# A change to a kernel

A Trainium2 kernel in raw Bass. Each change is traced through the code before it is run; then its result is given, and at the end why.

## The inputs

From the reference program:

~~~python
D_MODEL = 1024
BATCH = 1
SEQ = 256
DEPTH = 2
N_HEADS = 16
HEAD_DIM = D_MODEL // N_HEADS
N_MIXERS = 2
GRID_W = 64
NA_ROWS = 8
NA_COLS = 16
DIL_GROUPS = ((128, 1), (512, 4), (2048, 16))
N_GROUPS = len(DIL_GROUPS)
BAND_BLOCK = 128
D_FF = -(-8 * D_MODEL // (3 * 256)) * 256
RMS_EPS = 1e-6
NEG_INF = -1e30
N_A_LAYERS = (DEPTH + 1) // 2
N_B_LAYERS = DEPTH // 2
DEPTH_2 = 1
CTX_LEN = 256
N_MOD = 6
ADA_SCALE = 0.5
LN_EPS = 1e-5
DN_ALPHA = (2 * DEPTH_2) ** 0.25
DN_BETA = (8 * DEPTH_2) ** -0.25
SSD_HEADS = 8
SSD_HEAD_DIM = 64
SSD_INNER = SSD_HEADS * SSD_HEAD_DIM
SSD_GROUPS = 2
SSD_STATE = 128
SSD_CONV = 3
SSD_CHUNK = 128
SSD_XBC = SSD_INNER + 2 * SSD_GROUPS * SSD_STATE
RWKV_HEADS = 4
RWKV_HEAD_DIM = 64
RWKV_WIDTH = RWKV_HEADS * RWKV_HEAD_DIM
RWKV_DECAY_LORA = 64
RWKV_ICLR_LORA = 64
RWKV_GATE_LORA = 128
RWKV_COLS = 3 * RWKV_WIDTH + 2 * RWKV_DECAY_LORA + 2 * RWKV_ICLR_LORA + RWKV_GATE_LORA
RWKV_LNX_EPS = 64e-5
GLA_HEADS = 4
GLA_KEY_DIM = 32
def setup_inputs(seed=0):
    out = dict(first_inputs(seed))
    for name, value in second_inputs(seed + 1).items():
        if name != "x":
            out[name + "_2"] = value
    return out
def setup_inputs(seed=0):
    import zlib
    import numpy as np
    out = dict(_drawn_inputs(seed))
    spreads = {}
    factors = {'ctx_2': 16.051,
     'c_ctx_2': 5.481,
     'ada_b_2': 2.754,
     'ssd_conv_b_2': 56.67,
     'ssd_dt_bias_2': 37.24,
     'ssd_a_log_2': 30.752,
     'ssd_d_2': 170.854,
     'ssd_norm_w_2': 45.488,
     'rwkv_mu_2': 3.347,
     'rwkv_w0_2': 11.426,
     'rwkv_w2_2': 58.982,
     'rwkv_a0_2': 8.0,
     'rwkv_a2_2': 7.732,
     'rwkv_kk_2': 200.0,
     'rwkv_ka_2': 6.956,
     'rwkv_rk_2': 5.953,
     'rwkv_lnx_w_2': 200.0,
     'rwkv_lnx_b_2': 200.0,
     'gla_gu_2': 17.46,
     'gla_gb_2': 24.003,
     'gla_norm_w_2': 200.0,
     'ln2_b_2': 2.804}
    for name, (base, spread) in spreads.items():
        noise = np.random.default_rng([zlib.crc32(name.encode()), seed]).standard_normal(out[name].shape)
        drawn = base * np.exp(spread * noise) if base else spread * noise
        out[name] = jnp.asarray(drawn.astype(out[name].dtype))
    for name, factor in factors.items():
        out[name] = (out[name] * factor).astype(out[name].dtype)
    return out
~~~

## The kernel

This version passes the check below. Parts that the changes do not touch are left out, as marked.

~~~python
from contextlib import ExitStack
import numpy as np
import concourse.bass as bass
from concourse import mybir
F32 = mybir.dt.float32
F32R = mybir.dt.float32r
I32 = mybir.dt.int32
ALU = mybir.AluOpType
ACT = mybir.ActivationFunctionType
X = mybir.AxisListType.X
P = 128
D = 1024
KC = D // P
SEQ = 256
CTX = 256
NT = SEQ // P
# ... lines 17 to 19 left out
HD = 64
GRID_W = 64
GRID_H = SEQ // GRID_W
NA_COLS = 16
RPB_R, RPB_C = 15, 31
GROUPS = 3
# ... lines 26 to 35 left out
TOP_K = 8
# ... lines 37 to 94 left out
    for j in range(shifts, 9):
        order.append(("shift", j))
    return order
SECOND_USE = {
# ... lines 99 to 111 stand in the diff
    p = np.arange(P)[:, None]
    i = np.arange(P)[None, :]
    f = {}
    f["ident"] = (p == i)
# ... lines 116 to 183 left out
    start = np.clip(c - NA_COLS // 2, 0, GRID_W - NA_COLS)
    k = np.arange(GRID_W)[None, :]
    win = np.where((k >= start) & (k < start + NA_COLS), 0.0, -1e30).astype(np.float32)
    return names, {"cst": np.concatenate(parts, 1), "lev_masks": masks, "tri_masks": fm, "rk_masks": blocks,
                   "neg_dist": nd.reshape(P, -1), "na_window": win}
def program(nc, d, out, names):
    ctx = ExitStack()
    sems = {}
    def S(name):
        name = SECOND_USE.get(name, (name, 0))[0]
        if name not in sems:
            sems[name] = ctx.enter_context(nc.semaphore(name))
        return sems[name]
    def at(name, n):
        return S(name), SECOND_USE.get(name, (name, 0))[1] + n
# ... lines 199 to 201 left out
    psum = ctx.enter_context(nc.psum_tensor("psum", [P, 8, 512], F32))
    top = [0]
    high = [0]
    def alloc(*shape, dt=F32):
        n = int(np.prod(shape))
        a = mem[:, top[0]:top[0] + n]
        top[0] += -(-n // 8) * 8
        high[0] = max(high[0], top[0])
        assert top[0] <= MEM, (top[0], shape)
        if dt is not F32:
            a = a.bitcast(dt)
        names_ = "abcd"[:len(shape)]
        if len(shape) > 1:
            a = a.rearrange(f"p ({' '.join(names_)}) -> p {' '.join(names_)}",
                            **{k: v for k, v in zip(names_[1:], shape[1:])})
        return a
    def bc(ap, axis, n):
        a = ap.unsqueeze(axis)
        shape = list(a.shape)
        shape[axis] = n
        return a.to_broadcast(shape)
    def bank(b, n=512, off=0):
        return psum[:, b, off:off + n]
# ... lines 225 to 228 left out
    cst = alloc(sum(n for _, n in names.values()))
    x_tok = alloc(NT, D)
    def C(name):
        o, n = names[name]
        return cst[:, o:o + n]
# ... lines 234 to 240 left out
    gain_b = alloc(D)
# ... lines 242 to 251 left out
    HI = 3
    split_at = MEM - KC * SEQ - HI * SLOT - 4 * SEQ
# ... lines 254 to 258 left out
    oT = xn.rearrange("p t c -> p (t c)").rearrange("p (c s) -> p c s", c=KC)
    w_hi_f, w_hi = zip(*(both(f"w_hi{q}", split_at + KC * SEQ + q * SLOT, 1, SLOT) for q in range(HI)))
    w_lo = [both(f"w_lo{q}", ring_at + q * SLOT, 1, SLOT)[1] for q in range(SLOTS)]
    hid_hi_f, hid_hi = both("hid_hi", hid_at, 2, 2 * SEQ)
    hid_lo = both("hid_lo", split_at + KC * SEQ + HI * SLOT, 2, 2 * SEQ)[1]
    def hi_lo(n, c, w):
        return [r[:, 0, 0:c * w].rearrange("p (c w) -> p c w", c=c) for r in (w_hi[n % HI], w_lo[n % SLOTS])]
    def split_product(pe, out, lhs, rhs, start, stop, **kw):
        for k, (a, b) in enumerate(((0, 0), (0, 1), (1, 0))):
# ... lines 268 to 297 left out
    def hi_act(act, n, i=None):
        load_no = 16 * (n // SLOTS + 1)
        act.wait_ge(S(f"slot_loaded{n % SLOTS}"), load_no if i is None else 16 * i + load_no)
        used = n - HI + 1
        if used > 0:
            act.wait_ge(S("item_used"), used if i is None else 6 * i + used)
        act.activation(w_hi[n % HI][:, 0, :], ring[:, n % SLOTS, :], ACT.Copy).then_inc(S("w_hi"), 1)
    def lo_dve(dve, n, i=None):
        no = split_no(n)
        dve.wait_ge(S("w_hi"), no if i is None else 6 * i + no)
        dve.tensor_tensor(w_lo[n % SLOTS][:, 0, :], ring[:, n % SLOTS, :], w_hi_f[n % HI][:, 0, :], ALU.subtract
                          ).then_inc(S("w_split"), 1)
# ... lines 310 to 318 left out
    def ctx_root_act(act):
        act.wait_ge(S("norm_var"), 1)
        act.activation(stat[:, 1, 0:NT], stat[:, 0, 0:2 * NT].rearrange("p (t s) -> p t s", s=2)[:, :, 1],
                       ACT.Sqrt, bias=ln_eps, scale=1.0).then_inc(S("norm_root"), 1)
# ... lines 323 to 341 left out
    def ctx_out_act(act):
# ... lines 343 to 345 left out
        for q in range(4):
            act.wait_ge(S("norm_turned"), 4 * k + q + 1)
            for c in (2 * q, 2 * q + 1):
                act.activation(uT[:, c, 0:CTX], bank(q, CTX, (c % 2) * CTX), ACT.Identity, scale=modT[:, 1, 1, c:c + 1],
                               bias=modT[:, 0, 1, c:c + 1]).then_inc(S("norm_T"), 1)
# ... lines 351 to 377 left out
    def rms_root_act(act):
        k = norm_n["act"]
        for t in range(NT):
            if k:
                act.wait_ge(S("x_added"), NT * (k - 1) + t + 1)
            else:
                act.wait_ge(S("x_in"), 16)
# ... lines 385 to 393 left out
    def rms_hi_act(act, gain, first, turned=False):
        k = norm_n["act"]
        norm_n["act"] += 1
        for q in range(4):
            act.wait_ge(S("norm_turned"), 4 * k + q + 1)
            for c in (2 * q, 2 * q + 1):
                o, i = x_hi[:, c, :], turned_bank(first, c)
                if turned:
                    o, i = residues(o), by_residue(i)
                act.activation(o, i, ACT.Copy, scale=gain[:, c:c + 1]).then_inc(S("norm_T"), 1)
# ... lines 404 to 410 left out
    def rms_lo_dve(dve, gain, first, turned=False):
        k = norm_n["dve"]
        norm_n["dve"] += 1
        for c in range(KC):
            dve.wait_ge(S("norm_T"), KC * k + c + 1)
            o, i, hi = x_lo[:, c, :], turned_bank(first, c), x_hi_f[:, c, :]
            if turned:
# ... lines 418 to 432 left out
    def turn_pe(pe, rows, done):
        for q in range(4):
# ... lines 435 to 438 left out
            ins.then_inc(S(done), 1)
# ... lines 440 to 455 left out
    def residual_act(act, item_count):
# ... lines 457 to 459 left out
        for t in range(NT):
# ... lines 461 to 465 left out
            act.activation(stat[:, 1, t:t + 1], stat[:, 0, t:t + 1], ACT.Sqrt, bias=rms_eps, scale=1.0 / D
                           ).then_inc(S("post_root"), 1)
    def residual_dve(dve):
        k = res_n["dve"]
        res_n["dve"] += 1
        dve.wait_ge(S("gain_b"), 16 * (k + 1))
        for t in range(NT):
            dve.wait_ge(S("post_root"), NT * k + t + 1)
            link(dve, "dve", dve.reciprocal(stat[:, 3, t:t + 1], stat[:, 1, t:t + 1]))
            link(dve, "dve", dve.scalar_tensor_tensor(xn[:, t, :], banks(4 + 2 * t, 2), stat[:, 3, t:t + 1], gain_b,
                                                      ALU.mult, ALU.mult))
            dve.tensor_tensor(x_tok[:, t, :], x_tok[:, t, :], xn[:, t, :], ALU.add).then_inc(S("x_added"), 1)
    def experts_sp(sp, n, up, down):
# ... lines 479 to 485 left out
        with sp.Fori(1, (n - 1) // 2) as i:
            for j in range(2):
                srcs = list(up(2 * i + 1 + j)) + [down(2 * i + j)]
                for m, w in enumerate(srcs):
# ... lines 490 to 564 left out
    def experts_dve(dve, tag, n, base, beside=None, late=None):
        eb = EX_BASE[tag]
        cb = {"ff0": 0, "ff1": 2 * N_FF}[tag]
        def lo(m, i):
            lo_dve(dve, base + m, i)
        def one(e, used, parity):
            dve.wait_ge(S("ex_silu"), e + (eb + 1))
            done = 2 * e + cb
            dve.wait_ge(S("item_used"), used)
            dve.tensor_tensor(gate_act, gate_act, bank(1), ALU.mult).then_inc(S("ex_chain"), 1)
            dve.wait_ge(S("ex_chain"), done + 1)
            dve.tensor_copy(hid_hi[:, parity, :], gate_act).then_inc(S("ex_chain"), 1)
            dve.wait_ge(S("ex_chain"), done + 2)
# ... lines 578 to 592 left out
                if beside and not last:
                    for m in range(2):
                        beside(dve, i, 2 * j + m)
        pairs = (n - 1) // 2
# ... lines 597 to 606 stand in the diff
    na_inv = alloc(2 * HEADS)
    na_window = gate_act[:, 0:GRID_W]
    assert top[0] <= split_at
    top[0] = base_top
# ... lines 611 to 623 left out
    NA_QKV = 0
    NA_WO = 12
    FF0 = 16
    DIL_QKV = FF0 + 3 * N_FF
    DIL_WO = DIL_QKV + 12 * GROUPS
    FF1 = DIL_WO + 4
# ... lines 630 to 639 stand in the diff
        def product(m, half, w):
            o = bank(6 + m % 2, SEQ, half * SEQ)
            hs = slice(half * P, (half + 1) * P)
            for c in range(KC):
                if m + half == 0:
                    x_part(pe, "na", c)
                if NA_ITEMS[m][1] < 2:
                    lhs, rhs = [a[:, c, hs] for a in w], (x_hi[:, c, :], x_lo[:, c, :])
                else:
                    lhs, rhs = (x_hi[:, c, hs], x_lo[:, c, hs]), [a[:, c, :] for a in w]
                ins = split_product(pe, o, lhs, rhs, c == 0, c == KC - 1)
# ... lines 651 to 658 stand in the diff
                r = slice(HD * x, HD * x + HD)
                ins = pe.matmul(bank(2 * (q % 2) + x, SEQ), qT[r, 2 * hb + hp, t * P:(t + 1) * P],
                                kT[r, 2 * hb + hp, :], start=True, stop=True)
            ins.then_inc(S("na_scores"), 1)
        def turn(q):
            pe.wait_ge(*at("na_scaled", q + 1))
            if q:
                pe.wait_ge(*at("na_pT", q))
            for x in range(2):
# ... lines 668 to 684 stand in the diff
            if m < len(NA_ITEMS):
                if half == 0:
                    w = take_split(pe, KC, 256)
                    if m >= 2:
                        pe.wait_ge(S(f"qkv_moved{m % 2}"), m // 2)
# ... lines 690 to 699 stand in the diff
    def na_move(eng, m):
        hb, kind = NA_ITEMS[m]
        eng.wait_ge(S("item_used"), NA_QKV + m + 1)
        src = bank(6 + m % 2).rearrange("p (a b) -> p a b", a=2)
        if kind == 2:
            return v_tok[:, :, 256 * hb:256 * hb + 256], src, 1.0
        return (qT, kT)[kind][:, 2 * hb:2 * hb + 2, :], src, (HD ** -0.5, 1.0)[kind]
    def na_act(act):
        def exp(q):
            act.wait_ge(*at("na_max", q + 1))
            if q >= 2:
                act.wait_ge(*at("na_turned", q - 1))
            for x in range(2):
# ... lines 713 to 738 stand in the diff
            dve.wait_ge(S("na_bias_ready"), hb + 1)
            dve.wait_ge(*at("na_scores", q + 1))
            if q >= 2:
                dve.wait_ge(*at("na_exp", 2 * q - 2))
            dve.tensor_tensor(na_s[:, q % 2], psum[:, b:b + 2, 0:SEQ],
                              na_bias[:, h:h + 2, 2 - 2 * t:6 - 2 * t, :].rearrange("p h a b -> p h (a b)"), ALU.add
                              ).then_inc(S("na_biased"), 1)
            dve.wait_ge(*at("na_biased", q + 1))
            dve.tensor_reduce(na_max[:, 2 * q:2 * q + 2], na_s[:, q % 2], X, ALU.max, negate=True
                              ).then_inc(S("na_max"), 1)
# ... lines 749 to 754 left out
            ins.then_inc(S("na_scaled"), 1)
        for s in NA_SLOTS:
            m, half = divmod(s, 2)
            if half == 1 and m < len(NA_ITEMS) and m % 2 == 1:
# ... lines 759 to 778 stand in the diff
    def dil_item(hb, g, kind):
        return 9 * hb + (2 * g + kind if kind < 2 else 6 + g)
    def dil_pe(pe):
        def product(n, half, w):
# ... lines 783 to 805 left out
        def scores(q):
            hb, hp, t = heads2(q)
            moved(pe, 12 + dil_item(hb, GROUPS - 1, 0))
            moved(pe, 12 + dil_item(hb, GROUPS - 1, 1))
# ... lines 810 to 812 left out
            for x in range(2):
                r = slice(HD * x, HD * x + HD)
                pe.matmul(bank(2 * (q % 2) + x, SEQ), qt[r, 0, hp, t * P:(t + 1) * P], kt[r, 0, hp, :], start=True, stop=True)
            for k in range(2):
                for y in range(2):
                    for x in range(2):
# ... lines 819 to 821 left out
                        ins = pe.matmul(psum[HD * o:HD * o + HD, 2 * (q % 2) + x, SEQ + HD * k:SEQ + HD * k + HD],
                                        qt[r, g, hp, own], kt[r, g, hp, own], start=True, stop=True)
            ins.then_inc(S("dil_scores"), 1)
        def turn(q, x):
            u = 2 * q + x
            pe.wait_ge(*at("dil_scaled", u + 1))
            if q:
                pe.wait_ge(*at("dil_pT", u - 1))
                if x:
                    pe.wait_ge(*at("dil_o", q))
# ... lines 832 to 834 left out
        def values(q):
            hb, hp, t = heads2(q)
            pe.wait_ge(*at("dil_pT", 2 * q + 2))
            moved(pe, 12 + dil_item(hb, GROUPS - 1, 2))
            v = dil_v[hb % 2]
            for j in range(4):
                for x in range(2):
                    e = slice(2 * HD * hp + HD * x, 2 * HD * hp + HD * x + HD)
                    if j < 2:
                        cols_, lhs = slice(0, P), v[:, 0, j, e]
                        rhs = dil_pT[:, x, j * P:(j + 1) * P]
                    else:
                        cols_, lhs = slice(HD * (j - 2), HD * (j - 1)), v[:, j - 1, t, e]
                        rhs = dil_pT[:, x, SEQ + HD * (j - 2):SEQ + HD * (j - 1)]
                    ins = pe.matmul(psum[HD * x:HD * x + HD, 5, DIL_W + cols_.start:DIL_W + cols_.stop], lhs, rhs,
                                    start=j == 0, stop=j >= 2, skip_group_check=True)
            ins.then_inc(S("dil_pv"), 1)
        for s in SLOTS2:
# ... lines 853 to 860 left out
            for q in range(PAIRS2):
# ... lines 862 to 865 left out
                elif s == START[q] + 6:
                    values(q)
# ... lines 868 to 870 left out
        hb, g, kind = DIL_ITEMS[n]
# ... lines 872 to 888 left out
    def dil_act(act):
        def exp(q, x):
# ... lines 891 to 894 left out
            act.activation(dil_p[:, x, :], dil_s[:, x, :], ACT.Exp, bias=dil_max[:, u:u + 1],
                           accum_out=dil_sum[:, u:u + 1]).then_inc(S("dil_exp"), 1)
        def turned(q, x):
            act.wait_ge(*at("dil_turned", 2 * q + x + 1))
            if q:
                act.wait_ge(*at("dil_pv", q))
            act.activation(dil_pT[:, x, :], bank(4 + x, DIL_W), ACT.Copy).then_inc(S("dil_pT"), 1)
        for s in SLOTS2:
            n, half = divmod(s, 2)
            if half == 1 and n < len(DIL_ITEMS) and n % 2 == 0:
                for dst, src, f in dil_move(act, n):
                    ins = act.activation(dst, src, ACT.Copy, scale=f)
                ins.then_inc(S("qkv_moved0"), 1)
            for q in range(PAIRS2):
# ... lines 909 to 911 left out
                elif s == START[q] + 3:
                    turned(q, 0)
                elif s == START[q] + 4:
                    turned(q, 1)
                elif s == START[q] + 6:
                    hb, hp, t = heads2(q)
                    act.wait_ge(*at("dil_pv", q + 1))
                    act.activation(by_residue(oT[:, 2 * hb + hp, :])[:, 2 * t:2 * t + 2],
                                   bank(5, P, DIL_W).rearrange("p (r i) -> p r i", r=2), ACT.Copy).then_inc(S("dil_o"), 1)
            if half == 1 and n < len(DIL_ITEMS):
                hi_act(act, DIL_QKV + n + HI)
    def dil_dve(dve):
        def biased(q, x):
            hb, hp, t = heads2(q)
# ... lines 926 to 929 left out
            dve.scalar_tensor_tensor(dil_s[:, x, :], neg_dist[t], slope(4 * hb + 2 * hp + x),
# ... lines 931 to 935 left out
        def scaled(q, x):
# ... lines 937 to 939 left out
            dve.tensor_scalar(dil_p[:, x, :], dil_p[:, x, :], dil_inv[:, u:u + 1], None, ALU.mult
                              ).then_inc(S("dil_scaled"), 1)
        dve.wait_ge(S("stage_in"), 16 * 2)
        for s in SLOTS2:
# ... lines 944 to 948 left out
            for q in range(PAIRS2):
                if s == START[q] + 2:
                    scaled(q, 0)
                    scaled(q, 1)
                elif s == START[q]:
                    biased(q, 0)
# ... lines 955 to 963 stand in the diff
            hi_act(act, item + n)
    def o_split_dve(dve, key, item):
        for k, cs in enumerate((slice(0, 6), slice(6, 8))):
            dve.wait_ge(S("x_hi"), HI_NO[key] + k + 1)
            dve.tensor_tensor(x_lo[:, cs, :], oT[:, cs, :], x_hi_f[:, cs, :], ALU.subtract).then_inc(S("x_split"), 1)
        for n in range(3, 4 + EARLY):
            lo_dve(dve, item + n)
    def gain_load(act, src, k):
        act.dma_start(gain_b, src.to_broadcast([P, D])).then_inc(S("gain_b"), 16)
    def g_row(name, layer):
        return d[name][layer:layer + 1, :]
    def block1_sp(sp):
        sp.wait_ge(S("x_in"), 16)
        W = d["na_w_qkv"][0]
        for hb, kind in NA_ITEMS:
# ... lines 979 to 983 left out
        for hb, g, kind in DIL_ITEMS:
# ... lines 985 to 996 left out
    def block1_pe(pe):
        pe.wait_ge(S("consts"), 16 * 3)
# ... lines 999 to 1008 left out
    def block1_act(act):
        act.dma_start(x_tok, d["x"][0].rearrange("(t p) c -> p t c", p=P)).then_inc(S("x_in"), 16)
        for k, n in enumerate(("norm_mix_pre", "norm_ffn_pre")):
            act.dma_start(gains[:, 2 * k:2 * k + 2, :], d[n].rearrange("l (p c) -> p l c", p=P)).then_inc(S("consts"), 16)
        act.dma_start(ident, d["cst"][:, 0:P]).then_inc(S("consts"), 16)
        act.wait_ge(S("eps_set"), 3)
        root_table(act)
        rms_root_act(act)
        act.wait_ge(S("consts"), 16 * 3)
        hi_act(act, NA_QKV)
# ... lines 1019 to 1031 stand in the diff
        rms_hi_act(act, gains[:, 2, :], 0)
        experts_act(act, "ff0", N_FF, FF0)
        for n in range(EARLY):
            hi_act(act, DIL_QKV + n)
        residual_act(act, DIL_QKV)
        rms_root_act(act)
        for t in range(NT):
            src = d["neg_dist"][:, t * DIL_W:(t + 1) * DIL_W]
            act.dma_start(neg_dist[t], src).then_inc(S("stage_in"), 16)
        gain_load(act, g_row("norm_mix_post", 1), 2)
# ... lines 1042 to 1048 stand in the diff
        rms_hi_act(act, gains[:, 3, :], 0)
        mod1_act(act)
        experts_act(act, "ff1", N_FF, FF1, ctx_root_act)
        act.wait_ge(S("mod_in"), 16 * 8)
        residual_act(act, MOD)
    def block1_dve(dve):
# ... lines 1055 to 1058 left out
        dve.wait_ge(S("consts"), 16 * 3)
        lo_dve(dve, NA_QKV)
        rms_lo_dve(dve, gains[:, 0, :], 6)
        for n in range(1, EARLY + 1):
            lo_dve(dve, NA_QKV + n)
        na_dve(dve)
        o_split_dve(dve, "wo0", NA_WO)
# ... lines 1066 to 1069 left out
        for n in range(EARLY):
            lo_dve(dve, DIL_QKV + n)
# ... lines 1072 to 1074 left out
        lo_dve(dve, DIL_QKV + EARLY)
        dil_dve(dve)
        o_split_dve(dve, "wo1", DIL_WO)
        residual_dve(dve)
        rms_rows_dve(dve)
        rms_lo_dve(dve, gains[:, 3, :], 0)
        experts_dve(dve, "ff1", N_FF, FF1, mod1_take, ctx_rows_dve)
# ... lines 1082 to 1087 stand in the diff
            pool.tensor_copy(dst[:, :, HD:], src[:, :, 0:HD]).then_inc(S("x_wrapped"), 1)
        pool.wait_ge(S("x_split"), X_NO["ff1"] + KC)
        mod1_pool(pool)
    TILES = ALL // P
# ... lines 1092 to 1122 left out
    def mod_inputs(act):
        act.dma_start(c_in[:, 0, :], d["c_2"][0].rearrange("(p c) -> p c", p=P)).then_inc(S("mod_in"), 16)
        act.dma_start(c_in[:, 1, :], d["c_ctx_2"].rearrange("(p c) -> p c", p=P)).then_inc(S("mod_in"), 16)
        act.dma_start(ada_cols, d["ada_b_2"][0].rearrange("(j p c) -> p j c", j=6, p=P)).then_inc(S("mod_in"), 16)
# ... lines 1127 to 1156 left out
    def mod_pe(pe):
        pe.wait_ge(S("mod_used"), N_ROWS1)
        for g, (j, v, half) in enumerate(MOD_SUMS):
# ... lines 1160 to 1164 left out
    def mod_dve(dve):
        for g, (j, v, half) in enumerate(MOD_SUMS):
# ... lines 1167 to 1170 left out
        for j in MOD_1:
            ins = dve.scalar_tensor_tensor(modT[:, j, :, :], modT[:, j, :, :], float(j), bc(ada_cols[:, j, :], 1, 2),
# ... lines 1173 to 1175 left out
    mod_acc = {2: xn[:, 0, :], 5: xn[:, 1, :], 3: gain_b, 4: hid.rearrange("p a b -> p (a b)")}
# ... lines 1177 to 1194 left out
    def mod2_pe(pe):
# ... lines 1196 to 1199 left out
        for m, j in enumerate((3, 4)):
# ... lines 1201 to 1220 left out
    def mix_jobs():
        for n, (c0, w, kind) in enumerate(mix_items):
# ... lines 1223 to 1249 left out
        c0, width, kind = mix_items[n]
# ... lines 1251 to 1272 left out
    def mix_move(eng, m):
# ... lines 1274 to 1278 left out
        if J_RW <= m < J_RW + 2:
            eng.wait_ge(S("gl_pv"), 2)
# ... lines 1281 to 1327 left out
    def shift_dve(dve, j):
# ... lines 1329 to 1335 left out
        og, xg = (v[:, 256:512].rearrange("p (r c) -> p r c", r=GRID_H) for v in (o, x))
# ... lines 1337 to 1343 left out
    gl_kt = alloc(TILES, P)
# ... lines 1345 to 1363 left out
    def gla_pe(pe):
# ... lines 1365 to 1377 left out
        for dr in range(2):
            if dr:
                pe.wait_ge(S("gl_decay"), 3 * dr)
# ... lines 1381 to 1390 left out
            pe.wait_ge(S("gl_kdec"), dr + 1)
# ... lines 1392 to 1395 left out
            pe.wait_ge(S("gl_kt"), dr + 1)
# ... lines 1397 to 1403 left out
            ins.then_inc(S("gl_adds"), 1)
# ... lines 1405 to 1425 left out
            ins.then_inc(S("gl_pv"), 1)
# ... lines 1427 to 1445 left out
    def gla_act(act):
        act.wait_ge(S("gl_na"), 1)
        link(act, "act", act.activation(la_e, la_e, ACT.Exp))
        act.activation(la_e, la_e, ACT.Ln, bias=1.0).then_inc(S("gl_ln"), 1)
# ... lines 1450 to 1452 left out
        for dr in range(2):
            act.wait_ge(S("gl_sums"), dr + 1)
            if dr:
                act.wait_ge(S("gl_pv"), dr)
            act.activation(gl_rest, bank(1), ACT.Exp, scale=1 / 16).then_inc(S("gl_decay"), 1)
            act.activation(gl_cum, bank(2, 256), ACT.Exp, scale=1 / 16).then_inc(S("gl_decay"), 1)
            act.activation(gl_tot, bank(2, TILES, 256), ACT.Exp, scale=1 / 16).then_inc(S("gl_decay"), 1)
            yield
            act.wait_ge(S("gl_kturn"), dr + 1)
            act.activation(gl_kt, bank(4).rearrange("p (t c) -> p t c", t=TILES), ACT.Copy).then_inc(S("gl_kt"), 1)
# ... lines 1463 to 1476 left out
    def gla_end_act(act):
# ... lines 1478 to 1480 left out
        act.activation(stat[:, 1, 0:8], stat[:, 0, 0:8], ACT.Sqrt, scale=1 / 64, bias=ln_eps).then_inc(S("group_root"), 1)
    def gla_dve(dve):
# ... lines 1483 to 1493 left out
        for dr in range(2):
            dve.wait_ge(S("gl_decay"), 3 * dr + 1)
            dve.tensor_tensor(gl_rest, gl_rest, gqkT[:, 1, :], ALU.mult).then_inc(S("gl_kdec"), 1)
            dve.wait_ge(S("gl_decay"), 3 * dr + 3)
# ... lines 1498 to 1501 left out
            dve.wait_ge(S("gl_adds"), dr + 1)
# ... lines 1503 to 1530 left out
    def gla_end_dve(dve):
        dve.wait_ge(S("gl_pv"), 2)
# ... lines 1533 to 1687 left out
    def ssd_turn_act(act, t):
        act.wait_ge(S("sd_turn"), t + 1)
        act.activation(xs_tok[:, t, :], bank(2 * (t % 2)), ACT.Copy).then_inc(S("sd_turn_out"), 1)
        act.activation(b_tok[:, t, :], bank(2 * (t % 2) + 1, 256), ACT.Copy).then_inc(S("sd_turn_out"), 1)
# ... lines 1692 to 1719 left out
    def ssd_pe(pe):
# ... lines 1721 to 1754 left out
        for k in range(3):
            for dr in range(2):
# ... lines 1757 to 1760 left out
                pe.wait_ge(S("sd_xde_n"), m + 1)
# ... lines 1762 to 1781 left out
    def ssd_act(act):
        act.dma_start(tri.rearrange("p a b -> p (a b)"), d["tri_masks"]).then_inc(S("stage_in"), 16)
        for dr in range(2):
            act.wait_ge(S("sd_adds"), dr + 1)
            act.activation(sd_h[:, dr, 0, :], bank(3 + dr), ACT.Copy).then_inc(S("sd_h_n"), 1)
# ... lines 1787 to 1808 left out
    def ssd_dve(dve):
        off = gain_b.rearrange("p (t c) -> p t c", t=NT)
        for k in range(3):
            for dr in range(2):
# ... lines 1813 to 1817 left out
                dve.tensor_tensor(by_head(sd_xde[:, dr, :]), by_head(xs_tok[:, t, :]), bc(sd_c[:, dr, t, :], 2, 64), ALU.mult
                                  ).then_inc(S("sd_xde_n"), 1)
# ... lines 1820 to 1835 left out
        def segment(m):
# ... lines 1837 to 1840 left out
            dve.tensor_tensor(sd_L[:, m % 2], banks(3 * (m % 2), 2).rearrange("p (h i) -> p h i", h=8),
                              bc(sums[:, dr, 0, 2 + t, :], 2, P), ALU.subtract).then_inc(S("sd_seg"), 1)
# ... lines 1843 to 2002 left out
    def rwkv_prep_act(act):
# ... lines 2004 to 2006 left out
        act.activation(v_t, psum[:, 4:6, :].rearrange("p b (t c) -> p (b t) c", t=2), ACT.Copy).then_inc(S("rk_vt"), 1)
# ... lines 2008 to 2010 left out
        for dr in range(2):
            act.wait_ge(S("rk_za"), dr + 1)
            for p2 in range(2):
                ins = act.activation(aTt[dr][:, p2, :], bank(6 + p2), ACT.Sigmoid,
                                     bias=vc("rwkv_a0")[:, 2 * dr + p2:2 * dr + p2 + 1])
# ... lines 2016 to 2025 left out
        act.activation(stat[:, 1, 0:4], stat[:, 0, 0:4], ACT.Sqrt, scale=1 / 256, bias=ln_eps).then_inc(S("group_root"), 1)
        act.dma_start(rk_mask.rearrange("p d n i -> p (d n i)"), d["rk_masks"]).then_inc(S("rk_tri"), 16)
        act.wait_ge(S("rk_gate"), 1)
        act.activation(rk_g, bank(5).rearrange("p (t c) -> p t c", t=NT), ACT.Copy).then_inc(S("rk_vt"), 1)
# ... lines 2030 to 2042 left out
    def rwkv_prep_dve(dve):
# ... lines 2044 to 2047 left out
        for dr in range(2):
            dve.wait_ge(S("rk_z"), dr + 1)
            dve.tensor_tensor(lw[dr], psum[:, 2 * dr:2 * dr + 2, :].rearrange("p b (t c) -> p (b t) c", t=2),
                              bc(vr("rwkv_w0")[:, dr * 256:dr * 256 + 256], 1, TILES), ALU.add).then_inc(S("rk_zb"), 1)
# ... lines 2052 to 2086 left out
        for m, (dr, kind, tp) in enumerate(RK_UNITS):
# ... lines 2088 to 2106 left out
        dr, kind, tp = RK_UNITS[m]
# ... lines 2108 to 2131 left out
        for m, (dr, kind, tp) in enumerate(RK_UNITS):
# ... lines 2133 to 2328 left out
    def rwkv_end_act(act):
        act.wait_ge(S("group_sums"), 3)
        act.activation(stat[:, 1, 0:8], stat[:, 2, 0:8], ACT.Sqrt, scale=1 / 64, bias=lnx_eps).then_inc(S("group_root"), 1)
# ... lines 2332 to 2378 left out
    def out_w_act(act, i, h):
        n, at_h = W_OUT + i, slice(1024 * h, 1024 * h + 1024)
        act.wait_ge(S(f"slot_loaded{n % SLOTS}"), 16 * (n // SLOTS + 1))
        act.activation(out_hi[i][:, 0, at_h], ring[:, n % SLOTS, at_h], ACT.Copy).then_inc(S("w_hi"), 1)
    def out_turned_act(act, k, b):
        c = OUT_PAIRS[k][0]
        act.wait_ge(S("o_turned"), k + 1)
        act.activation(y_hi[:, c:c + 2, :], bank(b).rearrange("p (c s) -> p c s", c=2), ACT.Copy).then_inc(S("o_T"), 1)
        if k == 2:
            act.wait_ge(S("x_split"), X_NO["wo2"] + 1)
        if k < 3:
            act.activation(y_plain[k % 2], bank(b), ACT.Copy).then_inc(S("o_T"), 1)
# ... lines 2391 to 2460 left out
    xg = alloc(2, KC, 2 * P)
# ... lines 2462 to 2464 left out
    one_hot_f, one_hot = zip(*(both(f"one_hot{q}", one_hot_at + q * 512, NT, 2 * P) for q in range(2)))
# ... lines 2466 to 2485 left out
    hid_T = gain_b[:, 512:768].rearrange("p (c j) -> p c j", c=2)
# ... lines 2487 to 2512 left out
    row8_at = alloc(NT, TOP_K, dt=I32)
# ... lines 2514 to 2520 left out
    def out_ln_act(act):
# ... lines 2522 to 2529 left out
        for c in range(KC):
            act.wait_ge(S("norm_turned"), 4 * 6 + c // 2 + 1)
            act.activation(aT[:, c, :], turned_bank(ROUTER_BANK, c), ACT.Identity, scale=modT[:, 4, 0, c:c + 1],
                           bias=modT[:, 3, 0, c:c + 1]).then_inc(S("norm_T"), 1)
# ... lines 2534 to 2641 left out
    sh_hid = hid.rearrange("p a b -> p (a b)")[:, 0:2 * SEQ]
    def shared_pe(pe):
        pe.wait_ge(*at("sh_up_in", 32))
        for k in range(2):
# ... lines 2646 to 2649 left out
            ins.then_inc(S("sh_up"), 1)
    def shared_down_pe(pe):
        pe.wait_ge(*at("sh_down_in", 16))
        pe.wait_ge(*at("sh_hid", 1))
# ... lines 2654 to 2660 left out
    def shared_act(act):
        act.wait_ge(*at("sh_up", 1))
        act.activation(gate_act, bank(0), ACT.Silu).then_inc(S("sh_silu"), 1)
    def shared_dve(dve):
        dve.wait_ge(*at("sh_silu", 1))
        dve.wait_ge(*at("sh_up", 2))
        dve.tensor_tensor(sh_hid, gate_act, bank(2), ALU.mult).then_inc(S("sh_hid"), 1)
# ... lines 2668 to 2742 left out
    def picks_dve(dve):
# ... lines 2744 to 2757 left out
        dve.tensor_scalar(row8_at, t8, -1.0, None, ALU.add).then_inc(S("row8_at"), 1)
# ... lines 2759 to 2764 left out
        kind, n = PAIRS[k]
# ... lines 2766 to 2768 left out
    def moe_sp(sp):
        sp.wait_ge(*at("item_used", MOE))
        for q, n in ((0, "sh_w1_2"), (1, "sh_w3_2")):
            sp.dma_start(w_rows[1][q], d[n][0].rearrange("(p c) n -> p (c n)", p=P)).then_inc(S("sh_up_in"), 16)
        sp.dma_start(w_rows[1][4], d["sh_w2_2"][0].rearrange("(p c) n -> p (c n)", p=P)).then_inc(S("sh_down_in"), 16)
# ... lines 2774 to 2780 left out
        for k, (kind, n) in enumerate(PAIRS):
            if kind != "own":
                continue
            if k == 1:
                up_rows(k, n, [1])
                down_rows(k, n, [1])
                sp.wait_ge(*at("sh_up", 2))
# ... lines 2788 to 2797 left out
    def moe_pool(pool):
        def fetch(dst, w, s, done):
            rows = d[w][0].rearrange("e (p c) n -> (e p) (c n)", p=P)
            pool.indirect_dma_start(dst, None, rows, bass.IndirectOffsetOnAxis(ap=spare_row[:, s:s + 1], axis=0),
                                    bounds_check=EXPERTS * P - 1, oob_is_err=False).then_inc(S(done), 16)
        pool.wait_ge(*at("spare_rows", 3))
        for k, (kind, n) in enumerate(PAIRS):
# ... lines 2805 to 2817 left out
    def gather_pe(pe, b, u):
        q = b % 2
        if u == 0:
            pe.wait_ge(*at("one_hot", 2 * b + 2))
        n = 4 * b + u
        if n >= 2:
            pe.wait_ge(*at("xg", 2 * (n - 1)))
# ... lines 2825 to 2829 left out
        ins.then_inc(S("x_gathered"), 1)
# ... lines 2831 to 2834 left out
    def moe_pe(pe):
# ... lines 2836 to 2843 left out
        for k in range(len(PAIRS)):
# ... lines 2845 to 2848 left out
            pe.wait_ge(*at("xg", KC * (b + 1)))
# ... lines 2850 to 2864 left out
            ins.then_inc(S("hid_turned"), 1)
            if b + 1 < BATCHES:
                gather_pe(pe, b + 1, 2 * x + 1)
            pe.wait_ge(*at("hid_T", k + 1))
# ... lines 2869 to 2877 left out
    def xg_act(act, b, u):
        act.wait_ge(*at("x_gathered", 4 * b + u + 1))
        after(act, "mx_up", 2 * b - 2)
        for i in range(2):
            c = 2 * u + i
            act.activation(xg[:, b % 2, c, :], bank((3, 2)[u % 2], 256, 256 * i), ACT.Identity,
                           scale=modT[:, 4, 0, c:c + 1], bias=modT[:, 3, 0, c:c + 1]).then_inc(S("xg"), 1)
    def y_out(act, k):
        kind, n = PAIRS[k]
# ... lines 2887 to 2901 left out
    def one_hot_dve(dve, k):
# ... lines 2903 to 2905 left out
        dve.tensor_tensor(o, bc(bc(C("rank1"), 1, 2), 1, NT), bc(pair_cols(k, place, spare_place), 3, 64), ALU.is_equal
                          ).then_inc(S("one_hot"), 1)
    def moe_dve(dve):
        for k in range(2, 4):
            one_hot_dve(dve, k)
        for k in range(len(PAIRS)):
# ... lines 2912 to 2915 left out
            dve.wait_ge(*at("hid_turned", k + 1))
            after(dve, "mx_y", k)
            dve.tensor_copy(hid_T, bank(1, 256).rearrange("p (c j) -> p c j", c=2)).then_inc(S("hid_T"), 1)
# ... lines 2919 to 2942 left out
    def take_pool(pool):
        pool.wait_ge(*at("row8_at", 1))
        pool.wait_ge(*at("x_gathered", 4 * BATCHES))
# ... lines 2946 to 2990 left out
    def block2_act(act):
# ... lines 2992 to 3008 left out
        act.wait_ge(*at("sh_hid", 1))
# ... lines 3010 to 3038 left out
    with ctx:
        block = ctx.enter_context(nc.Block())
        @block.sync
        def _(sp):
            block1_sp(sp)
            block2_sp(sp)
            for t in range(NT):
                sp.wait_ge(*at("x_final", t + 1))
                sp.dma_start(out.rearrange("a (t p) c -> p (a t) c", p=P)[:, t, :], x_tok[:, t, :]
                             ).then_inc(S("stored"), 16)
            sp.wait_ge(*at("stored", 32))
# ... lines 3050 to 3079 left out
    half, c = np.divmod(np.arange(P), GRID_W)
    at = (RPB_C * (5 - half) + NA_COLS - 1 - c)[:, None, None, None] + RPB_R * RPB_C * np.arange(HEADS)[:, None, None]
    at = at + RPB_C * np.arange(6)[:, None] + np.arange(GRID_W)
# ... lines 3083 to 3095 left out
def kernel(**inputs):
# ... lines 3097 to 3101 left out
    names, consts = constants()
# ... lines 3103 to 3112 left out
~~~

## The check

Each version is built for the chip and then run in the instruction-level simulator with its race detector on. The run must end, and the outputs must be finite and agree with the reference within bounds. A version can fail by a data race, a semaphore race, a deadlock, NaN or inf, wrong values, a read of memory that it has not written, or a refusal by the build. The simulator fills memory that was never written with NaN and refuses most reads of bytes that still belong to an earlier tile.

## Change 1, to the kernel above

~~~diff
--- before.py
+++ after.py
@@ -99,13 +99,13 @@
     "sd_skip": ("sd_a", 1), "sd_xdt_n": ("sd_u", 1),
     "rk_faded": ("sd_ln", 1),
     "x_wrapped": ("na_bias_ready", 4), "rows_first": ("eps_set", 3), "mod_done": ("x_hi", 4), "xr_hi": ("na_scores", 48), "xr_lo": ("na_exp", 32), "picked": ("na_turned", 16), "gates": ("na_pT", 16),
-    "sh_up": ("na_pv", 16), "sh_silu": ("na_o", 16), "sh_hid": ("na_max", 16), "dil_scaled": ("na_scores", 16),
+    "sh_up": ("na_pv", 8), "sh_silu": ("na_o", 8), "sh_hid": ("na_max", 16), "dil_scaled": ("na_scores", 16),
     "na_scaled": ("dil_max", 0), "dil_max": ("dil_max", 16), "na_biased": ("dil_biased", 0), "dil_biased": ("dil_biased", 16), "sh_down": ("dil_scores", 16),
     "ranked": ("dil_exp", 32), "placed": ("dil_turned", 32), "places_turned": ("dil_biased", 48),
     "spare_n": ("dil_pT", 32), "spare_end": ("dil_pv", 16), "spare_of": ("dil_o", 16), "spares": ("dil_max", 48),
     "spare_rows": ("gl_sums", 2), "mx_up": ("gl_lev", 14), "mx_hid": ("gl_q_n", 14), "mx_silu": ("gl_k_n", 14),
     "mx_y": ("gl_S_n", 6), "sh_added": ("gl_sc", 16), "x_final": ("mod_T", 8), "y_taken4": ("mod_rows0", 384), "y_taken5": ("mod_rows1", 384), "y1": ("gl_acc_n", 16),
-    "hid_turned": ("gl_pv", 2), "hid_T": ("gl_decay", 6), "one_hot": ("gl_adds", 2), "row8_at": ("gl_kt", 2), "x_gathered": ("gl_kdec", 2), "xg": ("sd_xde_n", 6), "stored": ("x_in", 16), "sh_up_in": ("na_bias_in", 48), "sh_down_in": ("gain_b", 64), "up_in0": ("consts", 48),
+    "hid_turned": ("gl_pv", 2), "hid_T": ("gl_decay", 6), "one_hot": ("gl_adds", 2), "row8_at": ("gl_kt", 2), "x_gathered": ("gl_kdec", 2), "xg": ("sd_xde_n", 6), "stored": ("x_in", 16), "sh_up_in": ("na_bias_in", 96), "sh_down_in": ("gain_b", 64), "up_in0": ("consts", 48),
     "up_in1": ("mod_in", 128), "down_in0": ("rk_tri", 32), "down_in1": ("stage_in", 64), "y_out0": ("router_in", 16), "y_out1": ("slot_loaded0", 384),
     "y_taken0": ("spare_up_in", 1024), "y_taken1": ("spare_down_in", 512)}
 def constants():
@@ -597,10 +597,11 @@
         with dve.Fori(0, pairs - 1) as i:
             pair(i, False)
         pair(pairs - 1, True)
+    PT_RING = 6
     qT, kT, v_tok = alloc(KC, SEQ), alloc(KC, SEQ), alloc(NT, D)
     na_bias = alloc(HEADS, 6, GRID_W)
     na_p = alloc(2, 2, SEQ)
-    na_pT = alloc(2, 4, P)
+    na_pT = alloc(PT_RING, 4, P)
     na_s = alloc(2, 2, SEQ)
     na_max = alloc(2 * HEADS)
     na_sum = alloc(2 * HEADS)
@@ -630,10 +631,12 @@
     MOD = FF1 + 3 * N_FF
     def moved(eng, m):
         eng.wait_ge(S(f"qkv_moved{m % 2}"), m // 2 + 1)
-    NA_ITEMS = [(hb, kind) for hb in range(4) for kind in range(3)]
+    NA_ITEMS = [(0, 0), (0, 1), (0, 2), (1, 0), (1, 1), (1, 2), (2, 0), (2, 1), (3, 0), (3, 1), (2, 2), (3, 2)]
+    NA_AT = {item: m for m, item in enumerate(NA_ITEMS)}
     PAIRS2 = HEADS
-    NA_START = [6 * (q // 4) + 5 + (0, 1, 3, 4)[q % 4] for q in range(PAIRS2)]
-    NA_SLOTS = range(NA_START[-1] + 4)
+    NA_START = [4, 5, 7, 8, 10, 11, 13, 14, 16, 17, 18, 19, 20, 21, 22, 23]
+    NA_VALUES = [max(NA_START[2 * j + 1] + 3, 2 * NA_AT[j // 2, 2] + 2 + j % 2) for j in range(KC)]
+    NA_SLOTS = range(NA_VALUES[-1] + 1)
     def heads2(q):
         return q // 4, q // 2 % 2, q % 2
     def na_pe(pe):
@@ -651,8 +654,8 @@
             return ins
         def scores(q):
             hb, hp, t = heads2(q)
-            moved(pe, 3 * hb)
-            moved(pe, 3 * hb + 1)
+            moved(pe, NA_AT[hb, 0])
+            moved(pe, NA_AT[hb, 1])
             if q >= 2:
                 pe.wait_ge(*at("na_biased", q - 1))
             for x in range(2):
@@ -668,17 +671,17 @@
                 for kc in range(2):
                     ins = pe.transpose(bank(4, P, (2 * x + kc) * P), na_p[:, q % 2, x, kc * P:(kc + 1) * P], ident)
             ins.then_inc(S("na_turned"), 1)
-        def values(q):
-            hb, hp, t = heads2(q)
-            pe.wait_ge(*at("na_pT", q + 1))
-            moved(pe, 3 * hb + 2)
-            if q:
-                pe.wait_ge(*at("na_o", q))
-            for kc in range(2):
-                for x in range(2):
-                    h = 4 * hb + 2 * hp + x
-                    ins = pe.matmul(psum[HD * x:HD * x + HD, 5, 0:P], v_tok[:, kc, h * HD:(h + 1) * HD],
-                                    na_pT[:, q % 2, 2 * x + kc, :], start=kc == 0, stop=kc == 1)
+        def values(j):
+            pe.wait_ge(*at("na_pT", 2 * j + 2))
+            moved(pe, NA_AT[j // 2, 2])
+            if j:
+                pe.wait_ge(*at("na_o", j))
+            for t in range(NT):
+                for kc in range(2):
+                    for x in range(2):
+                        h = 2 * j + x
+                        ins = pe.matmul(bank(5, P, t * P)[HD * x:HD * x + HD, :], v_tok[:, kc, h * HD:(h + 1) * HD],
+                                        na_pT[:, (2 * j + t) % PT_RING, 2 * x + kc, :], start=kc == 0, stop=kc == 1)
             ins.then_inc(S("na_pv"), 1)
         for s in NA_SLOTS:
             m, half = divmod(s, 2)
@@ -690,10 +693,11 @@
                 ins = product(m, half, w)
                 if half == 1:
                     ins.then_inc(S("item_used"), 1)
+            for j in range(KC):
+                if s == NA_VALUES[j]:
+                    values(j)
             for q in range(PAIRS2):
-                if s == NA_START[q] + 3:
-                    values(q)
-                elif s == NA_START[q] + 2:
+                if s == NA_START[q] + 2:
                     turn(q)
                 elif s == NA_START[q]:
                     scores(q)
@@ -713,26 +717,38 @@
                 u = 2 * q + x
                 act.activation(na_p[:, q % 2, x, :], na_s[:, q % 2, x, :], ACT.Exp, bias=na_max[:, u:u + 1],
                                accum_out=na_sum[:, u:u + 1]).then_inc(S("na_exp"), 1)
+        def turned(q):
+            act.wait_ge(*at("na_turned", q + 1))
+            if q >= PT_RING:
+                act.wait_ge(*at("na_pv", (q - PT_RING) // 2 + 1))
+            act.activation(na_pT[:, q % PT_RING], bank(4).rearrange("p (a b) -> p a b", a=4), ACT.Copy
+                           ).then_inc(S("na_pT"), 1)
         for s in NA_SLOTS:
             m, half = divmod(s, 2)
             if half == 1 and m < len(NA_ITEMS) and m % 2 == 0:
                 dst, src, f = na_move(act, m)
                 act.activation(dst, src, ACT.Copy, scale=f).then_inc(S("qkv_moved0"), 1)
+            for j in range(KC):
+                if s == NA_VALUES[j]:
+                    act.wait_ge(*at("na_pv", j + 1))
+                    act.activation(oT[:, j, :], bank(5, SEQ), ACT.Copy).then_inc(S("na_o"), 1)
             for q in range(PAIRS2):
-                if s == NA_START[q] + 3:
-                    hb, hp, t = heads2(q)
-                    act.wait_ge(*at("na_pv", q + 1))
-                    act.activation(oT[:, 2 * hb + hp, t * P:(t + 1) * P], bank(5, P), ACT.Copy).then_inc(S("na_o"), 1)
+                if s == NA_START[q] + 2:
+                    turned(q)
                 elif s == NA_START[q]:
                     exp(q)
             if half == 1 and m < len(NA_ITEMS):
                 hi_act(act, NA_QKV + m + HI)
+                if m in (0, 2, 4):
+                    bias_load(act, m // 2 + 1)
+                elif m == 5:
+                    act.wait_ge(S("na_bias_in"), 16 * 5)
+                    act.dma_start(cst[:, P:], d["cst"][:, P:]).then_inc(S("na_bias_in"), 16)
+                elif m == 7:
+                    gain_load(act, g_row("norm_mix_post", 0), 0)
+                elif m == 8:
+                    mod_inputs(act)
     def na_dve(dve):
-        def bias(hb):
-            if hb == 0:
-                dve.wait_ge(S("na_bias_in"), 48)
-            b = na_bias[:, 4 * hb:4 * hb + 4].rearrange("p h j k -> p (h j) k")
-            dve.tensor_tensor(b, b, bc(na_window, 1, 24), ALU.add).then_inc(S("na_bias_ready"), 1)
         def biased(q):
             hb, hp, t = heads2(q)
             b, h = 2 * (q % 2), 4 * hb + 2 * hp
@@ -759,20 +775,23 @@
                 dst, src, f = na_move(dve, m)
                 dve.tensor_scalar(dst, src, f, None, ALU.mult).then_inc(S("qkv_moved1"), 1)
             for q in range(PAIRS2):
-                if s == NA_START[q] + 2:
-                    dve.wait_ge(*at("na_turned", q + 1))
-                    if q >= 2:
-                        dve.wait_ge(*at("na_pv", q - 1))
-                    dve.tensor_copy(na_pT[:, q % 2], bank(4).rearrange("p (a b) -> p a b", a=4)
-                                    ).then_inc(S("na_pT"), 1)
-                elif s == NA_START[q] + 1:
+                if s == NA_START[q] + 1:
                     scaled(q)
                 elif s == NA_START[q]:
                     biased(q)
-            if half == 1 and m < len(NA_ITEMS):
-                lo_dve(dve, NA_QKV + m + HI)
-                if m % 3 == 1:
-                    bias(m // 3)
+            if half == 0 and 1 <= m <= len(NA_ITEMS):
+                lo_dve(dve, NA_QKV + m - 1 + HI)
+        dve.wait_ge(S("na_bias_in"), 16 * 6)
+    def bias_load(act, hb):
+        if hb:
+            act.wait_ge(S("na_bias_in"), 16 * (hb + 1))
+        act.dma_start(na_bias[:, 4 * hb:4 * hb + 4].rearrange("p h j k -> p (h j k)"),
+                      d["rpb_rows"][:, 24 * GRID_W * hb:24 * GRID_W * (hb + 1)]).then_inc(S("na_bias_in"), 16)
+    def na_pool(pool):
+        for hb in range(4):
+            pool.wait_ge(S("na_bias_in"), 16 * (hb + 2))
+            b = na_bias[:, 4 * hb:4 * hb + 4].rearrange("p h j k -> p (h j) k")
+            pool.tensor_tensor(b, b, bc(na_window, 1, 24), ALU.add).then_inc(S("na_bias_ready"), 1)
     DIL_ITEMS = [(hb, g, kind) for hb in range(4) for kinds in ((0, 1), (2,)) for g in range(GROUPS) for kind in kinds]
     START = [18 * (q // 4) + 12 + ((0, 4, 9, 13) if q < 12 else (0, 4, 7, 10))[q % 4] for q in range(PAIRS2)]
     SLOTS2 = range(START[-1] + 7)
@@ -955,9 +974,9 @@
                     biased(q, 1)
             if half == 1 and n < len(DIL_ITEMS):
                 lo_dve(dve, DIL_QKV + n + HI)
-    def o_split_act(act, done, item):
+    def o_split_act(act, done, counts, item):
         for k, cs in enumerate((slice(0, 6), slice(6, 8))):
-            act.wait_ge(*at(done, (12, 16)[k]))
+            act.wait_ge(*at(done, counts[k]))
             act.wait_ge(S("item_used"), item)
             act.activation(x_hi[:, cs, :], oT[:, cs, :], ACT.Copy).then_inc(S("x_hi"), 1)
         for n in range(3, 4 + EARLY):
@@ -1019,13 +1038,10 @@
         rms_hi_act(act, gains[:, 0, :], 6)
         hi_act(act, NA_QKV + 1)
         act.dma_start(na_window, d["na_window"]).then_inc(S("na_bias_in"), 16)
-        act.dma_start(na_bias.rearrange("p h j k -> p (h j k)"), d["rpb_rows"]).then_inc(S("na_bias_in"), 16)
+        bias_load(act, 0)
         hi_act(act, NA_QKV + EARLY)
-        act.dma_start(cst[:, P:], d["cst"][:, P:]).then_inc(S("na_bias_in"), 16)
-        gain_load(act, g_row("norm_mix_post", 0), 0)
-        mod_inputs(act)
         na_act(act)
-        o_split_act(act, "na_o", NA_WO)
+        o_split_act(act, "na_o", (6, 8), NA_WO)
         residual_act(act, NA_WO + 4)
         rms_root_act(act)
         gain_load(act, g_row("norm_ffn_post", 0), 1)
@@ -1042,7 +1058,7 @@
         rms_hi_act(act, gains[:, 1, :], 6, True)
         hi_act(act, DIL_QKV + EARLY)
         dil_act(act)
-        o_split_act(act, "dil_o", DIL_WO)
+        o_split_act(act, "dil_o", (12, 16), DIL_WO)
         residual_act(act, DIL_WO + 4)
         rms_root_act(act)
         gain_load(act, g_row("norm_ffn_post", 1), 3)
@@ -1082,6 +1098,7 @@
         mod_dve(dve)
         residual_dve(dve)
     def block1_pool(pool):
+        na_pool(pool)
         pool.wait_ge(S("x_split"), X_NO["dil"] + KC)
         for dst, src in ((xw_hi, x_hi), (xw_lo, x_lo)):
             pool.tensor_copy(dst[:, :, 0:HD], src[:, :, 3 * HD:]).then_inc(S("x_wrapped"), 1)
~~~

### Trace

1. The hunks in order.
- `SECOND_USE`: `sh_up` and `sh_silu` start at 8 on `na_pv` and `na_o`; `sh_up_in` starts at 96 on `na_bias_in`.
- `PT_RING = 6`: `na_pT` goes from 2 to 6 slots of 512 words.
- `NA_ITEMS`, `NA_AT`, `NA_START`, `NA_VALUES`, `NA_SLOTS`: a new schedule.
- `scores`: `moved` goes through `NA_AT`.
- `values(j)`: a head pair and both token tiles at once, into bank 5, columns 0 to 255.
- PE loop: `values` comes before the turns and scores.
- `na_act`: takes over the bank 4 copy (`turned`), copies bank 5 once per pair, and issues bias, `cst`, gain and mod loads.
- `na_dve`: loses `bias` and the `na_pT` copy; `lo_dve` moves one slot later; a final wait for 96 is added.
- `bias_load` and `na_pool` are new; Pool adds the window.
- `o_split_act` takes counts (6, 8) or (12, 16).
- `block1_act` loses the early loads; `block1_pool` calls `na_pool`.

2. Does every second-use count agree? `values` runs for j = 0..7 with one `na_pv` each, and Act gives one `na_o` per j, so both end at 8, the new offsets. `turned` runs for 16 q, so `na_pT` still ends at 16, as `gates` expects. `na_turned`, `na_max` and `na_scores` keep one increment per q. `na_bias_ready` gets 4 from Pool, as `x_wrapped` expects. `na_bias_in` counts window, four biases and `cst`: 6 x 16 = 96. The counts agree.

3. Can a `na_bias_in` wait pass on a mixture of DMAs? The Trainium skill's DMA page warns that two transfers in flight on one semaphore may fill each other's count. Window and bias 0 are in flight together, but the first wait is for 32, the sum of both. `bias_load(1)` waits for 32 before issuing, 2 for 48, 3 for 64, and `cst` for 80. Each level therefore means that all earlier transfers landed. Pool waits for 32, 48, 64, 80, which matches.

4. Pool's operand legality: `pool.tensor_tensor(b, b, bc(na_window, 1, 24), ALU.add)` is fp32 with only SBUF operands, so the ban on PSUM is not touched. `b` is 24 x 64 per partition and the broadcast has that shape. The DMA slice is `24 * GRID_W` = 1536 columns, four heads of 6 x 64. The four blocks are disjoint, so no Pool instruction reads another's output. DVE reads a block after `na_bias_ready >= hb + 1`, and the increments come from Pool alone.
`na_window` lies in `gate_act`, which the later Silu overwrites. DVE waits for all four biases before its later work, and the expert phase follows that through the o-projection and residual. Closed.

5. The schedule by hand. Item m finishes in slot 2m+1. Scores for hb = 0 need items 0 and 1 (slot 3) and start at 4; hb = 1 needs 3 and 4 (slot 9), starts at 10; hb = 2 needs 6 and 7 (15), starts at 16; hb = 3 needs 8 and 9 (19), starts at 20.
`NA_VALUES` gives 8, 11, 14, 17, then max(20, 22) = 22, max(22, 23) = 23, max(24, 24) = 24, max(26, 25) = 26. All are distinct, and `NA_SLOTS` is 0..26. The last turn is at 25, so nothing falls outside the range.

6. Is the ring of six safe? `turned(q)` for q >= 6 overwrites the slot of q-6, which `values((q-6)//2)` reads, and waits for `na_pv` of `(q - 6) // 2 + 1`. q = 6 (slot 15) waits for 1, given at slot 8; q = 10 (slot 20) waits for 3, given at 14; q = 14 (slot 24) waits for 5, given at 22. All come from earlier PE slots. In turn `values(j)` waits for `na_pT` 2j+2, that is `turned(2j+1)`: j = 4 needs q = 9 at slot 19 and runs at 22; j = 7 needs q = 15 at 25 and runs at 26.

7. Does a cycle arise inside a slot? At slot 18 PE does product(9, 0), `turn(8)`, `scores(10)`. `turn(8)` needs `na_scaled` 9 (DVE slot 17) and `na_pT` 8 (Act slot 16). DVE's `biased(10)` needs `scores(10)` and exp(8). Act does `turned(8)`, then `exp(10)`, which needs `na_turned` 9 and `na_max` 11. None refers to a later slot.
At slot 17 PE does product(8, 1), `values(3)`, `scores(9)`. Act moves item 8, copies pair 3 after `na_pv` 4, then runs `exp(9)`. The Act order follows the PE order.
At slot 22 `values(4)` needs item 10, moved by Act in slot 21. At 24 `values(6)` needs item 11, moved by DVE in slot 23. No cycle.

8. The later `lo_dve`: slot 2m runs item m+2, for m = 1..12, giving items 3..14, the old set and order. Slot 24 exists. `hi_act` of item m+2 is in slot 2m-1, so its `w_hi` precedes. PE needs item m+2 in slot 2m+4 for m up to 9, and items 12 to 14 only after the last slot. A later split also delays a ring refill, but item n's split lies at slot 2n-4 and the next user's `hi_act` at 2(n+SLOTS)-5, which is later for every positive `SLOTS`. Closed.

9. PSUM in `values`: for t = 0 both kc finish in columns 0 to 127 on partitions 0-63 and 64-127; then t = 1 starts. Its `start=True` clears bits over the bank and those quadrants, but the Trainium skill's PSUM page says that data stays, and the t = 0 groups are complete. The x halves lie in different quadrants. Thus the interleaving is sound. One increment on the last matmul covers all, since matmuls complete in order by the TensorE page.
`values(j)` waits for `na_o` j before it rewrites bank 5, so Act's read and PE's write never meet. Bank 4: `turn(q)` waits for `na_pT` q, now Act's copy, which closes that reader too.

10. Values: h = 2j+x equals 4hb+2hp+x with j = 2hb+hp, and `oT[:, j, :]` takes columns t*128 as before. `o_split_act` takes chunks 0..5 after 6 pairs and 6..7 after 8. Item indices feed SP by iterating `NA_ITEMS`; the loading body is left out, but `product` and `na_move` read the same list.

11. `cst`, gain and mod loads are later. DVE's closing wait for 96 precedes its first work after the attention. The `gain_b` order is unchanged, and `residual_dve` waits for its first 16. Readers of `cst` in left-out lines cannot be checked.

12. Space: `na_pT` grows by 2048 words, 8 KiB. `MEM`, `base_top` and the left-out allocations are not printed, so `assert top[0] <= split_at` cannot be evaluated. The same holds for any buffer placed by number over the shifted `na_s` and `na_max`.

13. Weighing: no fault follows from the printed lines. The riskiest new access is `turned` writing a `na_pT` slot, closed by the `na_pv` wait of `(q - PT_RING) // 2 + 1`. What remains is the unseen space sum and unseen users of `cst`. The forecast is a pass.

Verdict before the run: it passes the check (chance of passing: 83 in 100).

### Result

The version passed the check. It also gave the right result on a Trainium2 chip.

## Why change 1 passed

A near version failed with a data race:

~~~text
PsumBankConflict: PSUM bank conflict (core 0): Activation READ(psum) and the earlier PE WRITE(psum) both use PSUM bank 5, partitions 0-31, and nothing orders them: the earlier instruction is PE instruction #683 and engine Activation is only synchronized with PE instructions through #680.
Prior Instruction I-1449 :  PE Matmult out=[dt.float32@psum_set+2688:[[4096, 64], [1, 128]]] in=[dt.float32@mem_49_set+40152:[[53200, 128], [1, 128]], dt.float32@mem_49_set+30808:[[53200, 128], [1, 64]]] start_tensor_calc=False stop_tensor_calc=True tile_size=(128, 64) tile_position=(0, 0) 
[cut]
~~~

From that version to this one (the hunks that bear on the fault; 5 others are left out):

~~~diff
--- before.py
+++ after.py
@@ -636,5 +636,5 @@
     PAIRS2 = HEADS
     NA_START = [4, 5, 7, 8, 10, 11, 13, 14, 16, 17, 18, 19, 20, 21, 22, 23]
-    NA_VALUES = [max(s + 3, 2 * NA_AT[q // 4, 2] + 2 + q % 4 // 2) for q, s in enumerate(NA_START)]
+    NA_VALUES = [max(NA_START[2 * j + 1] + 3, 2 * NA_AT[j // 2, 2] + 2 + j % 2) for j in range(KC)]
     NA_SLOTS = range(NA_VALUES[-1] + 1)
     def heads2(q):
@@ -672,15 +672,15 @@
                     ins = pe.transpose(bank(4, P, (2 * x + kc) * P), na_p[:, q % 2, x, kc * P:(kc + 1) * P], ident)
             ins.then_inc(S("na_turned"), 1)
-        def values(q):
-            hb, hp, t = heads2(q)
-            pe.wait_ge(*at("na_pT", q + 1))
-            moved(pe, NA_AT[hb, 2])
-            if q >= 4:
-                pe.wait_ge(*at("na_o", q - 3))
-            for kc in range(2):
-                for x in range(2):
-                    h = 4 * hb + 2 * hp + x
-                    ins = pe.matmul(bank(5, P, q % 4 * P)[HD * x:HD * x + HD, :], v_tok[:, kc, h * HD:(h + 1) * HD],
-                                    na_pT[:, q % PT_RING, 2 * x + kc, :], start=kc == 0, stop=kc == 1)
+        def values(j):
+            pe.wait_ge(*at("na_pT", 2 * j + 2))
+            moved(pe, NA_AT[j // 2, 2])
+            if j:
+                pe.wait_ge(*at("na_o", j))
+            for t in range(NT):
+                for kc in range(2):
+                    for x in range(2):
+                        h = 2 * j + x
+                        ins = pe.matmul(bank(5, P, t * P)[HD * x:HD * x + HD, :], v_tok[:, kc, h * HD:(h + 1) * HD],
+                                        na_pT[:, (2 * j + t) % PT_RING, 2 * x + kc, :], start=kc == 0, stop=kc == 1)
             ins.then_inc(S("na_pv"), 1)
         for s in NA_SLOTS:
@@ -694,7 +694,8 @@
                 if half == 1:
                     ins.then_inc(S("item_used"), 1)
+            for j in range(KC):
+                if s == NA_VALUES[j]:
+                    values(j)
             for q in range(PAIRS2):
-                if s == NA_VALUES[q]:
-                    values(q)
                 if s == NA_START[q] + 2:
                     turn(q)
@@ -728,10 +729,9 @@
                 dst, src, f = na_move(act, m)
                 act.activation(dst, src, ACT.Copy, scale=f).then_inc(S("qkv_moved0"), 1)
+            for j in range(KC):
+                if s == NA_VALUES[j]:
+                    act.wait_ge(*at("na_pv", j + 1))
+                    act.activation(oT[:, j, :], bank(5, SEQ), ACT.Copy).then_inc(S("na_o"), 1)
             for q in range(PAIRS2):
-                if s == NA_VALUES[q]:
-                    hb, hp, t = heads2(q)
-                    act.wait_ge(*at("na_pv", q + 1))
-                    act.activation(oT[:, 2 * hb + hp, t * P:(t + 1) * P], bank(5, P, q % 4 * P), ACT.Copy
-                                   ).then_inc(S("na_o"), 1)
                 if s == NA_START[q] + 2:
                     turned(q)
~~~

Bank 5 is where it could most easily have broken: PE writes each head pair there and Act copies it out. In the passing version `values(j)` waits for `na_o` of j before any matmul, and Act raises `na_o` only on the copy of the whole bank region, after `na_pv` of j + 1. Writes and read therefore alternate.

The near version gave each q a quarter of the bank and waited only `if q >= 4`, for `na_o` of `q - 3`. Separate columns do not help. The Trainium skill's PSUM page says two engines on one bank and quadrant collide whatever the columns, and the message reports bank 5, partitions 0-31.

The message's offset 2688 is 5 x 512 + 128, so q % 4 is 1. The operand addresses differ by 9344, and `v_tok`, `na_bias` and `na_p` put `na_pT` 9216 after `v_tok`; of q = 1, 5, 9, 13 only q = 9 fits. In that version `values(8)` and `values(9)` both fall in slot 22, so #683 is the third matmul of `values(9)`, with Act synchronized only through #680, the end of `values(8)`. The Act read is likely the copy of q = 8. `values(9)` waits for `na_o` 6 and `na_pT` 10; `turned(9)` sits in Act's slot 19, ahead of that copy, so neither orders it.

The trace in hindsight. The forecast was right. Step 9 decided it: "waits for `na_o` j before it rewrites bank 5" is the line whose weaker form failed in the near version. Step 13 ranked the `na_pT` ring as riskiest; the ring closes, and the near run shows bank 5 was the tighter place. Slots, counts and waits in steps 2, 3, 5, 6, 7 and 8 recount as given. Steps 10, 11 and 12 leaned on left-out lines; the pass settles that the build accepted the space and that no unseen `cst` user raced in the simulator, and the chip result was right too.

To carry over. When a PSUM bank is divided by columns so that one engine writes the next part while another reads the last, check that a wait orders every write after the previous read of that bank and quadrant, because disjoint columns do not prevent a collision.
